# A change to a kernel

A Trainium2 kernel in Tile. Each change is traced through the code before it is run; then its result is given, and at the end why.

## The inputs

From the reference program:

~~~python
D_MODEL = 1024
BATCH = 1
SEQ = 512
DEPTH = 1
GRID_W = 64
CTX_LEN = 256
D_A = D_MODEL
HEAD_A = 64
H_A = D_A // HEAD_A
R_W = 64
R_A = 64
R_G = 128
SHIFT_W = 3
GN_EPS = 64e-5
D_B = D_MODEL
CHUNK = 128
G_B = 8
C_B = D_B // G_B
N_EXP = 16
CAP_FACTOR = 2
D_FF = 2 * D_MODEL
N_RWKV = 3 * D_A + 2 * R_W + 2 * R_A + R_G
N_IN = N_RWKV + 2 * D_B + 2 * D_MODEL
ALPHA = (2 * DEPTH) ** 0.25
BETA = (8 * DEPTH) ** -0.25
LN_EPS = 1e-5
_first_inputs = first_inputs
_narrow_inputs = first_inputs
DEPTH_2 = 2
N_EVEN = (DEPTH_2 + 1) // 2
N_ODD = DEPTH_2 // 2
EPS = 1e-6
DA_HEADS = 4
DA_HEAD_DIM = 64
DA_WIDTH = DA_HEADS * 2 * DA_HEAD_DIM
Q_BLOCK = 128
T5_BUCKETS = 32
T5_MAX_DIST = 128
LRU_WIDTH = D_MODEL // 2
LRU_BLOCKS = 8
LRU_BLOCK = LRU_WIDTH // LRU_BLOCKS
CONV_W = 4
CONV_PAD = (2, 1)
LRU_C = 8.0
EVEN_IN = 4 * DA_WIDTH + 2 * LRU_WIDTH
EVEN_MIX = DA_WIDTH + LRU_WIDTH
NA_HEADS = 16
NA_HEAD_DIM = 64
NA_WIDTH = NA_HEADS * NA_HEAD_DIM
NA_WIN_R = 8
NA_WIN_C = 16
def setup_inputs(seed=0):
    out = dict(first_inputs(seed))
    for name, value in second_inputs(seed + 1).items():
        if name != "x":
            out[name + "_2"] = value
    return out
def setup_inputs(seed=0):
    import zlib
    import numpy as np
    out = dict(_drawn_inputs(seed))
    spreads = {}
    factors = {'ada_b_2': 6.959,
     'norm_g_2': 8.0,
     'final_g_2': 8.519,
     't5_table_2': 8.0,
     'da_lam_2': 8.0,
     'da_subln_g_2': 8.0,
     'lru_conv_b_2': 8.0,
     'lru_w_a_2': 3.358,
     'lru_b_a_2': 47.69,
     'lru_b_x_2': 8.0,
     'na_rpb_2': 8.0}
    for name, (base, spread) in spreads.items():
        noise = np.random.default_rng([zlib.crc32(name.encode()), seed]).standard_normal(out[name].shape)
        drawn = base * np.exp(spread * noise) if base else spread * noise
        out[name] = __import__('jax').numpy.asarray(drawn.astype(out[name].dtype))
    for name, factor in factors.items():
        out[name] = (out[name] * factor).astype(out[name].dtype)
    return out
~~~

## The kernel

This version passes the check below. Parts that the changes do not touch are left out, as marked.

~~~python
import math
from collections import deque
from contextlib import ExitStack
import numpy as np
import concourse.bacc as _bacc
import concourse.bass as bass
import concourse.tile as _tile
from concourse import mybir
from concourse.bass_utils import run_bass_kernel_spmd as _run
F32 = mybir.dt.float32
F32R = mybir.dt.float32r
F16 = mybir.dt.float16
# ... lines 13 to 16 left out
PSUM = bass.MemoryType.PSUM
# ... lines 18 to 32 left out
    same = (i[:, None] // 64) == (i[None] // 64)
# ... lines 34 to 119 left out
    kk = np.arange(256)
# ... lines 121 to 126 left out
def pack(inp):
    g = lambda n: np.asarray(inp[n])
    A = dict(_consts())
# ... lines 130 to 146 left out
    A["wz"] = np.stack([w[:, c:c + 128].reshape(8, 128, 128).transpose(1, 0, 2) for c in cols])
# ... lines 148 to 151 left out
    A["a0c"] = np.concatenate([_chan(g("a0")[0]), _chan(g("w0")[0])], 1)
# ... lines 153 to 165 left out
    _pack3(g, A)
    return {k: np.ascontiguousarray(v) for k, v in A.items()}
# ... lines 168 to 177 stand in the diff
    def dump(self, name, ap):
        if name in self.dbg:
            self.nc.sync.dma_start(self.dbg[name], ap)
    def pool(self, ctx, name, bufs=1, space=None, side=None):
        if side is not None:
            return ctx.enter_context(self.tc.tile_pool(name=name, bufs=bufs, side=side))
        if space is None:
            return ctx.enter_context(self.tc.tile_pool(name=name, bufs=bufs))
        return ctx.enter_context(self.tc.tile_pool(name=name, bufs=bufs, space=space))
    def mm(self, out, lhsT, rhs, start=True, stop=True):
        self.queue(self.nc.tensor.matmul(out, lhsT, rhs, start=start, stop=stop))
        n = math.prod(rhs.shape[1:])
        self.work += max(n * (4 if rhs.dtype == F32 else 1) * lhsT.shape[0] / 128, 48) + 24
    def tp(self, out, in_):
        self.queue(self.nc.tensor.transpose(out, in_, self.cb["ident"]))
        self.work += 280
    def queue(self, ins):
        if self.in_order:
            if self.last is not None:
                self.after(ins, self.last)
            self.last = ins
    def after(self, ins, prev):
        ins = getattr(ins, "ins", ins)
        prev = getattr(prev, "ins", prev)
        self.tc.add_manual_dep(ins, prev.name, mybir.DependencyInfo(
            mybir.DependencyClass.NoSync, mybir.DependencyReason.DATA), reason="issue order")
# ... lines 204 to 213 left out
    def ln_stats(self, pool, xs, n, eps, tag):
        nc = self.nc
        mv = pool.tile([128, n, 2], F32, name=tag + "mv", tag=tag + "mv")
        for i, x in enumerate(xs):
            st = pool.tile([128, 2, 6], F32, name=tag + "st", tag=tag + "st")
# ... lines 219 to 223 left out
        rs = pool.tile([128, n], F32, name=tag + "rs", tag=tag + "rs")
# ... lines 225 to 227 left out
        nc, A = self.nc, self.A
# ... lines 229 to 251 left out
    def layer_norm(self, pool, X, g, b, tag):
        nc = self.nc
        mv, rs = self.ln_stats(pool, [X[:, i, :] for i in range(4)], 4, 1e-5, tag)
# ... lines 255 to 260 left out
    def ln_norm(self, pool, out, v, tag):
        nc = self.nc
        mv, rs = self.ln_stats(pool, [v], 1, 1e-5, tag)
# ... lines 264 to 269 left out
        for h, eng in enumerate((self.nc.gpsimd, self.nc.vector)):
# ... lines 271 to 304 left out
def body(tc, A, out, dbg=None, upto="all"):
    with ExitStack() as ctx:
# ... lines 307 to 309 left out
        if got is None or upto in ("sgu", "rwkv"):
# ... lines 311 to 316 left out
class Cut:
    def __init__(self, tiles):
        self.tiles = tiles
    def __getitem__(self, i):
        p, kk, c = i
        return self.tiles[kk // 4][p, kk % 4, c]
def drain(gen):
    while True:
# ... lines 325 to 328 left out
def t1(k, ctx, upto):
    nc, A, tc = k.nc, k.A, k.tc
    with ExitStack() as c1:
        ch = ExitStack()
# ... lines 333 to 339 stand in the diff
        cc = ExitStack()
        hcp = k.pool(cc, "hcp")
# ... lines 342 to 348 left out
        def wload(src, n=128, pool=None):
            pool = pool or wp
            H, L = [], []
            for a in (0, 4):
                wl = pool.tile([128, 4, n], F32R, name="wl", tag="wl")
                wh = pool.tile([128, 4, n], F32R, name="wh", tag="wh")
                w = pool.tile([128, 4, n], F32, name="wst", tag="wst")
                nc.sync.dma_start(w, src[:, a:a + 4])
                nc.scalar.copy(wh, w)
                nc.gpsimd.tensor_tensor(wl, w, wh.bitcast(F32), ALU.subtract)
                H.append(wh)
                L.append(wl)
            return Cut(H), Cut(L)
        def gemm3(p, L, R, ls, rs):
            seq = ((0, 0), (0, 1), (1, 0))
            for kk in range(8):
# ... lines 365 to 378 stand in the diff
            return res if c else res[0]
        def zchunk(ci, c=True):
            return drain(zsteps(ci, c))
        def shift(dst, off, n, p, ti):
            w = lambda i: taps[:, ti, i:i + 1]
            d = dst[:, off:off + n]
            nc.scalar.activation(d, p, AF.Identity, scale=w(1))
# ... lines 386 to 410 left out
        nc.scalar.activation(SG, SG, AF.Tanh, scale=0.5)
# ... lines 412 to 417 left out
        with k.tc.tile_pool(name="cst", bufs=2) as cst:
            for j in range(8):
                for q in range(2):
                    W = wload(A["wz"][3 + 3 * j + q])
                    p = pst.tile([128, 256], F32, "zk", "g")
                    gemm3(p, W, HC, sl, sl)
                    st = cst.tile([128, 256], F32, name="kvs", tag="kvs")
# ... lines 425 to 432 left out
def t1_h(k, pst, HX, HC):
    nc, A = k.nc, k.A
    with ExitStack() as c2:
# ... lines 436 to 445 left out
        for (src, n, H, ci) in ((ct, 2, HC, 1), (xt, 4, HX, 0)):
            mv, rs = k.ln_stats(sp, [src[:, i, :] for i in range(n)], n, 1e-5, f"l{n}")
# ... lines 448 to 461 left out
def t1_sgu(k, pst, zchunk, wload, HX, YS):
    nc, A = k.nc, k.A
    with ExitStack() as c2:
# ... lines 465 to 468 left out
        V = up.tile([128, 4, 1024], F32, name="V")
# ... lines 470 to 475 left out
        for q in range(4):
            W = wload(A["wzv"][q], 256, wvp)
# ... lines 478 to 484 left out
        mv, rs = k.ln_stats(sp, [V[:, i, :] for i in range(4)], 4, 1e-5, "ls")
# ... lines 486 to 501 left out
def t1_rwkv(k, ctx, ch, pst, wp, zsteps, wload, shift, L, YS, YA, GD, PC, upto):
    nc, A = k.nc, k.A
    cb = k.cb
    CH = ExitStack()
    with CH as c2:
# ... lines 507 to 523 left out
        sp = k.pool(c2, "rs", 2)
# ... lines 525 to 537 left out
        nj = 8
        env = dict(ng=0)
        SL = [slice(0, 4), slice(4, 8)]
        bc = lambda m: m.unsqueeze(1).to_broadcast([m.shape[0], 4, m.shape[1]])
# ... lines 542 to 551 left out
                t[nm] = tp.tile(shp, F32, name=nm, tag=nm, bufs=2)
                nc.sync.dma_start(t[nm], src)
# ... lines 554 to 563 stand in the diff
                k.mm(pss[:, i, :], t["sq"][:, 128 * i:128 * i + 128], cb["hsel"])
            ss = sp.tile([128, 12], F32, name="ss", tag="ss")
# ... lines 566 to 572 stand in the diff
            for (a, n) in ((0, 2), (2, 4)):
                pr_ = pst.tile([128, 512], F32, "rbt", "g")
                for i in range(n):
                    for h, (ha, hb_) in enumerate(HALF):
                        c = 2 * (a + i) + h
                        k.mm(pr_[ha:hb_, 128 * i:128 * i + 128], rs[:, c:c + 1].to_broadcast([128, 64]), cb["ident"])
                s = slice(128 * a, 128 * (a + n))
                nc.vector.scalar_tensor_tensor(kk[:, s], kt[:, s], L["vec8"][:, 0, j:j + 1],
                                               pr_[:, :128 * n], ALU.mult, ALU.mult)
                yield 0
# ... lines 583 to 589 stand in the diff
            pv_ = vtrans(t["v"], 0, 4, "g")
            for s in range(2):
                nc.scalar.copy(RC[64:128, 4 * s:4 * s + 4, 0, :], pv_[64:128, 0:4])
                nc.scalar.copy(RC[0:64, 4 * s:4 * s + 4, 1, :], pv_[0:64, 0:4])
            for u in (0, 7):
                nc.gpsimd.memset(RC[0:64, u, 0, :], 0.0)
# ... lines 596 to 606 stand in the diff
            dirs = (1, 0) if part == 2 else (0, 1)
            m0 = 1 if part == 2 else 0
# ... lines 609 to 619 left out
            pw = [pst.tile([128, 2, 256], F32, "lw", "e") for _ in range(2)]
# ... lines 621 to 626 left out
            for s in range(2):
                nc.scalar.activation(sig[:, s, :], pw[s][:, 0, :], AF.Tanh, scale=0.5,
                                     bias=L["a0h"][:, 2 + dirs[s], j:j + 1])
            th = gp.tile([128, 2, 256], F32, name="th", tag="th")
            for s in range(2):
                nc.scalar.activation(th[:, s, :], pw[s][:, 1, :], AF.Tanh, scale=0.5,
                                     bias=L["a0h"][:, dirs[s], j:j + 1])
# ... lines 634 to 639 left out
            while not free(3):
                yield -1
            E = EP[env["ng"] % 3]
            g.update(E=E, n=env["ng"])
            env["ng"] += 1
            nc.scalar.activation(E[:, :, 1:65], pl, AF.Exp, scale=-EXPM)
            Ei = pl
            nc.scalar.activation(Ei, pl, AF.Exp, scale=EXPM)
            kd = gp.tile([128, 2, 256], F32, name="kd", tag="kd")
            nc.vector.tensor_scalar(kd, th, L["kac"][:, 1, j:j + 1], L["kac"][:, 0, j:j + 1], ALU.mult, ALU.add)
            BK = gp.tile([128, 8, 2, 64], F32, name="BK", tag="BK", bufs=2)
            sv = lambda q: q.rearrange("p s (c n) -> p s c n", n=64)
            for h, (a, b) in enumerate(HALF):
                eng = (nc.vector, nc.gpsimd)[h]
                bq = BK[a:b, :, h, :].rearrange("p (s c) n -> p s c n", s=2)
                kq = BK[a:b, :, 1 - h, :].rearrange("p (s c) n -> p s c n", s=2)
                nc.vector.scalar_tensor_tensor(bq, sv(th[a:b]), 1.0, winh(t["kk"], (a, b)), ALU.add, ALU.mult)
                eng.tensor_tensor(kq, sv(kd[a:b]), winh(t["k"], (a, b)), ALU.mult)
# ... lines 658 to 663 left out
            nc.vector.tensor_tensor(BK, BK, Ei.unsqueeze(2).to_broadcast([128, 8, 2, 64]), ALU.mult)
            BK = BK.rearrange("p u a n -> p u (a n)")
            def late():
                W = g["W"] = gp.tile([128, 8, 2, 128], F32, name="W", tag="W", bufs=3)
                for h in range(2):
                    a, b = HALF[h]
                    eng = nc.vector if h == 0 else nc.gpsimd
# ... lines 671 to 674 left out
                    wv = W[a:b, :, h, :].rearrange("p (s c) n -> p s c n", s=2)
                    eng.tensor_tensor(wv[:, :, :, 0:64], winh(t["kk"], (a, b)), eview(0, 2), ALU.mult)
# ... lines 677 to 682 stand in the diff
                    for c in range(4):
                        k.tp(p[:, c, :], BK[:, 4 * s + c, :])
                    for h in range(2):
# ... lines 686 to 691 stand in the diff
                    pp = [pst.tile([128, 4, 128], F32, "gram", "e") for _ in HALF]
                    for c in range(4):
                        u = 4 * s + c
                        for h, (a, b) in enumerate(HALF):
                            k.mm(pp[h][:, c, 0:nn], BK[a:b, u, :], W[a:b, u, h, 0:nn])
                        if c % 2:
                            yield 0
                    for h in range(2):
                        a, b = HALF[h]
                        a2, b2 = HALF[1 - h]
# ... lines 702 to 709 stand in the diff
                AH = g["AH"] = AHB[g["n"] % 2 * 2:][:2]
                for s in range(2):
# ... lines 712 to 716 left out
                    XX.append(x0)
                if part == 1:
                    while not free(2):
                        yield -1
                    t["Y"] = gp.tile([128, 8, 64], F32, name="Y", tag="Y", bufs=2)
# ... lines 722 to 728 left out
            return late
        def invert(g, s):
# ... lines 731 to 733 left out
            TT = g["TT"]
            def each(p, lt, rt):
# ... lines 736 to 753 stand in the diff
                each(q[:, 0], P, lambda a, b, u: XT[a:b, u, :])
                if lv < 5:
                    each(q[:, 1], XT, lambda a, b, u: P[a:b, u, :])
# ... lines 757 to 769 stand in the diff
            for u in range(4):
                k.mm(p[:, u, :], AH[:, u, :], X[:, 1, u, :], True, False)
# ... lines 772 to 778 stand in the diff
            yield 0
        def chain(j, t, g, part):
            R = t["RX"] if part else t["RC"]
            E, W, AM, LS, TT = g["E"], g["W"], g["AM"], g["LS"], g["TT"]
            for i in range(4):
# ... lines 784 to 786 left out
                elif part == 1:
# ... lines 788 to 793 left out
                st = u1 - u0
                last = part == 2 and i == 3
                p = pst.tile([128, 2, 64], F32, "rhs", "c")
                for s in range(2):
                    for h, (a, b) in enumerate(HALF):
                        k.mm(p[a:b, s, :], W[:, us[s], h, 0:64], R[:, us[s], h, :])
                rh = sp.tile([128, 2, 64], F32, name="rh", tag="rh", bufs=1)
                nc.scalar.copy(rh, p)
                if not last:
                    SD = sp.tile([128, 2, 64], F32, name="SD", tag="SD", bufs=1)
                    for s in range(2):
                        col = 1 if dirs[s] else 64
                        for h, (a, b) in enumerate(HALF):
                            nc.scalar.activation(SD[a:b, s, :], R[a:b, us[s], h, :], AF.Copy,
                                                 scale=E[a:b, us[s], col:col + 1])
                if part:
                    ys = pst.tile([128, 2, 2, 64], F32, "yy", "y")
# ... lines 811 to 817 stand in the diff
                        k.mm(p[a:b, s, :], TT[a:b, us[s], :], rh[a:b, s, :])
                for h, (a, b) in enumerate(HALF):
                    dst = R[a:b, u0:u1 + 1:st, h, :]
                    if h == 0:
# ... lines 822 to 828 stand in the diff
                            yield -1
                    p = pst.tile([128, 2, 64], F32, "ss", "c")
                    for s in range(2):
                        for h, (a, b) in enumerate(HALF):
                            k.mm(p[a:b, s, :], LS[:, h, us[s], :], R[:, us[s], h, :])
                if part:
                    for s in range(2):
                        for h, (a, b) in enumerate(HALF):
                            k.mm(ys[a:b, 1, s, :], AM[a:b, us[s], 64:128], R[a:b, us[s], h, :])
                if not last:
                    for s in range(2):
                        col = 1 if dirs[s] else 64
                        un = us[s] + (-1 if dirs[s] else 1)
                        Rn = R
                        if part == 0 and i == 3:
                            Rn = t["RX"]
                            un = 7 if dirs[s] else 0
                        for h, (a, b) in enumerate(HALF):
                            nc.vector.scalar_tensor_tensor(Rn[a:b, un, h, :], p[a:b, s, :],
                                                           E[a:b, us[s], col:col + 1], SD[a:b, s, :],
                                                           ALU.mult, ALU.add)
                if part:
                    yo = t["Y"][:, u0:u1 + 1:st, :]
                    if part == 1:
                        nc.scalar.copy(yo, ys[:, 0])
# ... lines 854 to 860 stand in the diff
            nc.vector.tensor_reduce(sm, Y, AX.X, ALU.add)
            nc.vector.tensor_scalar(sm, sm, 1.0 / 64, None, ALU.mult)
            nc.vector.tensor_tensor(Y, Y, sm.unsqueeze(2).to_broadcast([128, 8, 64]), ALU.subtract)
            sq = tp.tile([128, 8, 64], F32, name="gsq", tag="sq")
            nc.scalar.activation(sq, Y, AF.Square)
            sv = sp.tile([128, 8], F32, name="gsv", tag="gsv")
            nc.vector.tensor_reduce(sv, sq, AX.X, ALU.add)
            nc.vector.tensor_scalar(sv, sv, 1.0 / 64, 64e-5, ALU.mult, ALU.add)
            rs = sp.tile([128, 8], F32, name="grs", tag="grs")
            k.rsqrt(sp, rs, sv, 8, "gr")
            nc.gpsimd.tensor_tensor(Y, Y, rs.unsqueeze(2).to_broadcast([128, 8, 64]), ALU.mult)
            yield 0
        def finish2(j, t):
            Y = t["Y"]
            v8 = L["vec8"]
            pb = pst.tile([128, 512], F32, "bon", "g")
# ... lines 877 to 883 stand in the diff
                    k.mm(py[a:b, c, :], Y[a:b, c, :], cb["ident"][a:b, a:b])
# ... lines 885 to 887 left out
            pg = pst.tile([128, 512], F32, "gate", "g")
            k.mm(pg, t["g2"], L["SG"])
            nc.vector.scalar_tensor_tensor(bv, bv, v8[:, 4, j:j + 1], pg, ALU.add, ALU.mult)
            if j < nj - 1:
                nc.sync.dma_start(YA[:, j, :], bv)
            else:
                split2(k, *t["R7"], bv)
# ... lines 895 to 901 stand in the diff
        def split_rows(src, R, n):
            for c in range(n):
                f = wp.tile([128, 4, 128], F32, name="wst", tag="wst").rearrange("p a b -> p (a b)")
                nc.sync.dma_start(f, src[:, c, :])
                nc.scalar.copy(R[0][:, c, :], f)
                nc.gpsimd.tensor_tensor(R[1][:, c, :], f, R[0][:, c, :].bitcast(F32), ALU.subtract)
                yield 0
        def branch(wn, src, n, g, acc):
            W = None
            with ExitStack() as cs:
                R = [k.pool(cs, wn + str(i), side="right").tile([128, n, 512], F32R, name=f"{wn}r{i}") for i in range(2)]
                yield from split_rows(src, R, n)
                for c in range(8):
                    W = wload(A[wn][c])
                    th = tp.tile([128, 512], F32, name="mth", tag="sq")
                    nc.sync.dma_start(th, GD[:, c, :] if g else PC[:, c, 1, :])
                    if acc:
                        f = wp.tile([128, 4, 128], F32, name="wst", tag="wst").rearrange("p a b -> p (a b)")
                        nc.sync.dma_start(f, PC[:, c, 0, :])
                    p = pst.tile([128, 512], F32, "z", "g")
                    for kk in range(n):
                        for q, (a, b) in enumerate(((0, 0), (0, 1), (1, 0))):
                            k.mm(p, W[a][:, kk, :], R[b][:, kk, :], kk == 0 and q == 0, kk == n - 1 and q == 2)
# ... lines 925 to 931 left out
        def branch_b(j, t):
            ch.close()
            yield from branch("wb", YS, 8, 1, False)
        def branch_a(j, t):
            yield from branch("wa", YA, 7, 0, True)
# ... lines 937 to 939 left out
        def mod1(b):
            while pend:
                k.mods4(pst, *pend.pop(), "g")
# ... lines 943 to 948 left out
            if b % 4 == 3:
                if b < 32:
                    pend.append((env["S"], k.mod[:, 13 + b:17 + b], 13 + b))
                else:
                    c -= 3
                    pend.append((env["S"], k.mod2[:, c // 24, c % 24:c % 24 + 4], 48 + c))
# ... lines 955 to 1002 stand in the diff
                todo += [("k3", j, -1, load_k3), ("v1", j, -1, load_v1), ("r", j, -1, load_r),
                         ("v2", j, lead, load_v2)]
            todo += NG.get(j, [])
            if j == nj - 1:
                todo += [("b", j, -1, branch_b)]
            if j == nj:
                todo += [("a", nj - 1, -1, branch_a)]
            return todo
        def jobs():
            for j in range(nj + 2):
                if j < nj:
                    ts[j] = {}
                for job in todo_of(j):
                    if isinstance(job, int):
                        if job == 1 and gates:
                            yield from gate(gates.pop(0))
                        elif job == 0 and mods:
                            yield from mod1(mods.pop(0))
                        elif job > 1:
                            yield job
                        continue
                    n, jj, need, f = job
                    while done["chain"] < need:
                        yield -1
# ... lines 1027 to 1075 stand in the diff
def t2(k, ctx, X1, R7, PC, upto):
    nc, A, tc = k.nc, k.A, k.tc
    cb = k.cb
    R7, c7 = R7
    with ExitStack() as c1:
        pst = ps2(k.pool(c1, "ps2", 1, PSUM), dict(h=4, t=2, c=2))
        ring = deque()
        def grow(ctx_, name, n, **kw):
            p = ctx_.enter_context(tc.tile_pool(name=name, bufs=n, **kw))
# ... lines 1085 to 1090 left out
        grow(c1, "ring1", 2)
# ... lines 1092 to 1103 left out
        mp = c1.enter_context(tc.tile_pool(name="moe", bufs=1, side="right"))
        sp = c1.enter_context(tc.tile_pool(name="msp2", bufs=2, side="right"))
# ... lines 1106 to 1112 left out
        grow(c1, "ring2", 2, side="right")
# ... lines 1114 to 1120 left out
        def gather(q):
            hs = slice(256 * q, 256 * q + 256)
            for c in range(8):
# ... lines 1124 to 1127 left out
                nc.scalar.activation(XE[:, c, hs], p, AF.Identity, scale=sc2[:, c:c + 1],
                                     bias=k.mod[:, 24 + c, 0:1])
        def scatter_rows(g):
            S = []
            for n in range(2):
# ... lines 1133 to 1141 left out
                S.append(sp.tile([128, 512], F32R, name="S", tag=f"S{n}"))
                (nc.scalar.copy, nc.vector.tensor_copy)[n](S[n], p)
            pg = pst.tile([128, 2, 2], F32, "pg", "t")
# ... lines 1145 to 1157 left out
        S = None
        rows = None
        for e in range(16):
            es = slice(64 * e, 64 * e + 64)
            HT = sp.tile([128, 16, 64], F32, name="HT", tag="HT")
            for q in range(2):
# ... lines 1164 to 1182 left out
                if q == 0 and e % 2 == 0:
                    S = scatter_rows(e // 2)
# ... lines 1185 to 1190 left out
            py = pst.tile([128, 512], F32, "py", "t")
# ... lines 1192 to 1199 left out
            if lo == 0:
                Y = [[sp.tile([128, 512], F32R, name=f"Y{a}{b}", tag=f"Y{a}{b}", bufs=1) for b in range(2)]
# ... lines 1202 to 1225 left out
def merge(k, c2, pst, rp, X1, MG, XN, R7, PC, r):
    nc, A, tc = k.nc, k.A, k.tc
# ... lines 1228 to 1232 left out
    r.update(tri=cr[:, 0:128], one=cr[:, 128:256], iota=cr[:, 256:320])
# ... lines 1234 to 1236 left out
    wp = c2.enter_context(tc.tile_pool(name="wop", bufs=2, side="right"))
    W7 = [wp.tile([128, 8, 128], F32R, name=f"w7{i}", bufs=1) for i in range(2)]
    WO = [[wp.tile([128, 8, 512], F32R, name=f"wo{h}{i}", bufs=1) for i in range(2)] for h in range(2)]
    def wsplit(n, dst, src):
        f = wp.tile([128, 512], F32, name="wof", tag="wof", bufs=3)
        f = f.rearrange("p (c n) -> p c n", n=dst[0].shape[-1]) if len(dst[0].shape) > 2 else f
# ... lines 1243 to 1252 left out
    def wo_half(h):
        for kk in range(8):
            wsplit(kk, [w[:, kk, :] for w in WO[h]], A["wo"][128 * kk:128 * kk + 128, 512 * h:512 * h + 512])
    wo_half(0)
    nc.sync.dma_start(X1, A["x"].rearrange("(n p) d -> p n d", p=128))
    rows = wp.tile([128, 2, 1024], F32, name="l1rows", bufs=1)
# ... lines 1259 to 1264 stand in the diff
    brow = rp.tile([128, 16], F32, name="brow")
    nc.vector.tensor_copy(brow, pb)
    nc.vector.tensor_tensor(rw, rw, sc2.unsqueeze(2).to_broadcast([128, 8, 16]), ALU.mult)
    for c in range(8):
# ... lines 1269 to 1272 left out
        th = t[:, 1, :]
        nc.vector.scalar_tensor_tensor(th, th, 1.0, p, ALU.add, ALU.mult)
# ... lines 1275 to 1281 stand in the diff
        for a in (0, 4):
            p = pst.tile([128, 4, 128], F32, "h2t", "t")
# ... lines 1284 to 1286 left out
        for kk in range(8):
# ... lines 1288 to 1290 left out
    for i in range(4):
# ... lines 1292 to 1301 left out
        if prev is not None:
# ... lines 1303 to 1326 left out
    pt = pst.tile([16, 512], F32, "at", "t")
# ... lines 1328 to 1348 left out
def split2(k, hi, lo, src, scale=None):
# ... lines 1350 to 1354 left out
        nc.scalar.activation(hi, src, AF.Copy, scale=scale)
        nc.vector.scalar_tensor_tensor(lo, src, scale, hi.bitcast(F32), ALU.mult, ALU.subtract)
def t3(k, X, out, upto):
    nc, A, tc = k.nc, k.A, k.tc
    with ExitStack() as c1:
        pst = ps2(k.pool(c1, "ps3", 1, PSUM), dict(g=2, b=2, c=4))
# ... lines 1361 to 1369 left out
        def wload(src):
            Hs, Ls = [], []
            for a in (0, 4):
                wl = w3.tile([128, 4, 256], F32R, name="wl", tag="wl")
                wh = w3.tile([128, 4, 256], F32R, name="wh", tag="wh")
                w = w3.tile([128, 4, 256], F32, name="wst", tag="wst", bufs=2)
                nc.sync.dma_start(w, src[:, a:a + 4])
                nc.scalar.copy(wh, w)
                nc.gpsimd.tensor_tensor(wl, w, wh.bitcast(F32), ALU.subtract)
                Hs.append(wh)
                Ls.append(wl)
            return Cut(Hs), Cut(Ls)
# ... lines 1382 to 1396 left out
        def rstd(ss, n, tag):
            v = sm.tile([128, n], F32, name="n3v", tag=tag + "v", bufs=2)
            nc.vector.tensor_scalar(v, ss, 1.0 / 1024, 1e-6, ALU.mult, ALU.add)
            rs = sm.tile([128, n], F32, name="n3r", tag=tag + "r", bufs=2)
# ... lines 1401 to 1436 left out
def even(k, pst, X, sm, xs, wload, chunks, rows_of, rstd, norm_h, project):
    nc, A = k.nc, k.A
# ... lines 1439 to 1444 left out
    with ExitStack() as c2:
        pp = k.pool(c2, "eproj", 1)
        with ExitStack() as c3:
# ... lines 1448 to 1504 left out
            V = ap.tile([128, 4, 512], F32, name="V")
# ... lines 1506 to 1522 left out
            for h in range(4):
# ... lines 1524 to 1560 left out
                rs = bp.tile([128, 4], F32, name="ors", tag="ors")
# ... lines 1562 to 1588 left out
    nc.scalar.activation(u, ab, AF.Exp, scale=-1.0)
# ... lines 1590 to 1624 left out
def odd(k, pst, X, sm, xs, wload, chunks, rows_of, rstd, norm_h, project, out):
    nc, A = k.nc, k.A
    cb = k.cb
    with ExitStack() as c2:
# ... lines 1629 to 1633 left out
        with ExitStack() as c3:
# ... lines 1635 to 1637 left out
            V = ap.tile([128, 4, 1024], F32, name="oV", bufs=1)
# ... lines 1639 to 1658 left out
        def after(i, h):
# ... lines 1660 to 1662 left out
            if h == 3:
                s = sm.tile([128, 1], F32, name="fss", tag="fss", bufs=2)
                nc.vector.tensor_reduce(s, fs[:, i, :], AX.X, ALU.add)
                rs = rstd(s, 1, "n2")
# ... lines 1667 to 1669 left out
def neighbours(k, pst, bp, Q, KK, V, G, MX, c):
    nc, A = k.nc, k.A
    av = pst.tile([128, 512], F32, "oav", "b")
    P1, P2 = [], []
    for h in range(2):
        P1.append(pst.tile([128, 2, 256], F32, "ol1", "c"))
        P2.append(pst.tile([128, 384], F32, "ol2", "c"))
    for n, (q0, q1, k0, k1) in enumerate(((64, 192, 0, 256), (192, 320, 128, 384), (320, 448, 256, 512),
                                          (0, 64, 0, 128), (448, 512, 384, 512))):
        for h in range(2):
            r = slice(64 * h, 64 * h + 64)
            o = (P1[h][:, 0, :], P1[h][:, 1, :], P2[h][:, 0:256], P2[h][0:64, 256:384], P2[h][64:128, 256:384])[n]
            k.mm(o, Q[r, q0:q1], KK[r, k0:k1])
    for h in range(2):
# ... lines 1684 to 1689 left out
        L = bp.tile([128, 896], F32, name="oL", tag="oL")
# ... lines 1691 to 1694 left out
        for n, (src, o, w, bo) in enumerate(seg):
            nc.vector.tensor_tensor_reduce(L[:, o:o + w], src, bt[:, bo:bo + w], -1.0, 3e38,
                                           ALU.add, ALU.min, mx[:, n:n + 1])
            nc.scalar.activation(L[:, o:o + w], L[:, o:o + w], AF.Exp, scale=-1.0, bias=mx[:, n:n + 1],
# ... lines 1699 to 1717 left out
    o = bp.tile([128, 512], F32, name="oo", tag="oth")
    nc.vector.tensor_tensor(o, av, G, ALU.mult)
# ... lines 1720 to 1730 stand in the diff
    nc = _bacc.Bacc("TRN2", target_bir_lowering=False, num_devices=1)
    aps = {n: nc.dram_tensor(f"in_{n}", v.shape, mybir.dt.from_np(v.dtype), kind="ExternalInput").ap()
           for n, v in arr.items()}
    out = nc.dram_tensor("out_0", OUT_SHAPE, F32, kind="ExternalOutput").ap()
    with _tile.TileContext(nc) as tc:
        body(tc, aps, out)
    r = _run(nc, [{f"in_{n}": v for n, v in arr.items()}], core_ids=[0])
    return r.results[0]["out_0"].reshape(1, 512, 1024)
~~~

## The check

Each version is built for the chip and then run in the instruction-level simulator with its race detector on. The run must end, and the outputs must be finite and agree with the reference within bounds. A version can fail by a data race, a semaphore race, a deadlock, NaN or inf, wrong values, a read of memory that it has not written, or a refusal by the build. The simulator fills memory that was never written with NaN and refuses most reads of bytes that still belong to an earlier tile. Tile gives a tile its slot at its first write; tiles of one tag take their slots in the order in which the code first writes them, while other ready work may be reordered; a deadlock over slots is found when the kernel is built. The race detector takes semaphore waits and drains, with what follows from them, as order. Queue order serves between TensorE's matmuls and transposes, except in the row-tile case below; on another engine it does not order a compute instruction's write after an earlier compute instruction's read, whatever the distance. It also counts as data races, when nothing orders them, two engines on one PSUM bank and 32-partition quadrant, reads included; two matmuls from different row tiles of one tiling mode into one bank and quadrant; and two Pool instructions in which different Q7 cores both read or both write the same 16 partitions, the cores being counted from each operand's start partition. A wait on an engine's compute instruction covers its earlier compute instructions. Most reads of SBUF or PSUM bytes last written under another tensor's name are refused, padding included.

## Change 1, to the kernel above

~~~diff
--- before.py
+++ after.py
@@ -168,10 +168,62 @@
 OUT_SHAPE = (512, 1024)
 def ap_of(view, free):
     return bass.AP(view.tensor, view.offset, [list(view.ap[0])] + [list(f) for f in free])
+ENGINES = dict(tensor="PE", vector="DVE", scalar="ACT", gpsimd="Pool", sync="SP")
+class Meter:
+    def __init__(self, nc):
+        self._nc = nc
+        self.free = dict.fromkeys(ENGINES.values(), 0.0)
+        self.wrote, self.read, self.before = {}, {}, {}
+        self.end = 0.0
+    def __getattr__(self, name):
+        a = getattr(self._nc, name)
+        return _Engine(self, ENGINES[name], a) if name in ENGINES else a
+    def ready(self, *aps):
+        return max(self.wrote.get(a.tensor.name, 0.0) for a in aps)
+    def op(self, eng, name, args, kw):
+        aps = [a for a in list(args) + [kw.get("bias"), kw.get("scale")] if hasattr(a, "tensor")]
+        out, ins = aps[0].tensor.name, [a.tensor.name for a in aps[1:]]
+        n = math.prod(aps[0].shape[1:])
+        lat = 60
+        if eng == "PE":
+            passes = 4 if aps[1].dtype == F32 else 1
+            cost = 117 if name == "transpose" else (max(n * passes * aps[1].shape[0] / 128, 48) + 16) / 2.4
+            lat = 100
+        elif eng == "SP":
+            cost, lat = 50, 2000 + n * 2
+        else:
+            a, b = dict(DVE=(70, 1.04), ACT=(50, 0.92), Pool=(40, 2.3))[eng]
+            cost = a + b * n
+        t = max([self.free[eng]] + [self.wrote.get(i, 0.0) for i in ins])
+        if out in self.before:
+            t = max(t, self.read.get(self.before[out], 0.0))
+        import collections
+        self.__dict__.setdefault('st',collections.Counter()); self.__dict__.setdefault('bz',collections.Counter())
+        self.bz[eng]+=cost
+        if eng=='PE' and t>self.free[eng]+1:
+            why=max([(self.wrote.get(i,0.0),i) for i in ins]+([(self.read.get(self.before[out], 0.0),'WAR '+self.before[out])] if out in self.before else []))[1]
+            import re
+            self.st[(getattr(self,'cur',None),re.sub(r'_\d+','',out),re.sub(r'_\d+','',why))]+=t-self.free[eng]
+        t += cost
+        self.free[eng] = t
+        self.wrote[out] = max(self.wrote.get(out, 0.0), t + lat)
+        self.end = max(self.end, t + lat)
+        for i in ins:
+            self.read[i] = max(self.read.get(i, 0.0), t + 60)
+class _Engine:
+    def __init__(self, meter, eng, a):
+        self._m, self._e, self._a = meter, eng, a
+    def __getattr__(self, name):
+        f = getattr(self._a, name)
+        def call(*args, **kw):
+            r = f(*args, **kw)
+            self._m.op(self._e, name, args, kw)
+            return r
+        return call
 class K:
     def __init__(self, tc, A, dbg=None):
         self.tc = tc
-        self.nc = tc.nc
+        self.nc = Meter(tc.nc)
         self.A = A
         self.dbg = dbg or {}
         self.in_order, self.last, self.work = False, None, 0
@@ -333,7 +385,7 @@
         ctx.enter_context(ch)
         hp = k.pool(ch, "hp", side="right")
         dp = k.pool(ctx, "dram", 1, DRAM)
-        pst = ps2(k.pool(c1, "ps1", 1, PSUM))
+        pst = ps2(k.pool(c1, "ps1", 1, PSUM), None, nc)
         HX = [hp.tile([128, 8, 512], F32R, name=f"hx{i}") for i in range(2)]
         wp = k.pool(c1, "wp", 3)
         sp = k.pool(c1, "small", 1)
@@ -365,14 +417,18 @@
                 for n, (a, b) in enumerate(seq):
                     k.mm(p, L[a][ls(kk)], R[b][rs(kk)], kk == 0 and n == 0, kk == 7 and n == 2)
         sl = lambda kk: (slice(None), kk, slice(None))
-        def zsteps(ci, c=True, W=None):
-            W = W or wload(A["wz"][ci])
+        ahead = {}
+        def zsteps(ci, c=True, then=None):
+            W = ahead.pop(ci) if ci in ahead else wload(A["wz"][ci])
+            yield W[1].tiles[0]
             res = []
             for n, H in ((512, HX), (256, HC))[:1 + c]:
                 p = pst.tile([128, n], F32, "z", "g")
                 for kk in range(8):
                     for q, (a, b) in enumerate(((0, 0), (0, 1), (1, 0))):
                         k.mm(p, W[a][:, kk, :], H[b][:, kk, :], kk == 0 and q == 0, kk == 7 and q == 2)
+                    if kk == 3 and then is not None:
+                        ahead[then] = wload(A["wz"][then])
                     if kk % 2 == 2 - 1:
                         yield 0
                 res.append(p)
@@ -554,10 +610,11 @@
         def load_k1(j, t):
             t["k"] = kt = tp.tile([128, 768], F32, name="k", tag="k", bufs=2)
             nc.sync.dma_start(kt[:, 0:256], L["KVC"][:, j, 0])
-            pk = yield from zsteps(3 + 3 * j, c=False)
+            pk = yield from zsteps(3 + 3 * j, c=False, then=zthen(3 + 3 * j))
             shift(kt, 256, 512, pk, 8 + j)
             t["sq"] = sq = tp.tile([128, 768], F32, name="sq", tag="sq")
             nc.scalar.activation(sq, kt, AF.Square, scale=L["vec8"][:, 0, j:j + 1])
+            yield sq
         def load_k2(j, t):
             pss = pst.tile([128, 6, 2], F32, "ss", "g")
             for i in range(6):
@@ -566,7 +623,7 @@
             nc.vector.tensor_scalar(ss, pss.rearrange("p a b -> p (a b)"), 1e-12, None, ALU.max)
             t["rs"] = rs = sp.tile([128, 12], F32, name="rskk", tag="rskk")
             k.rsqrt(sp, rs, ss, 12, "rk")
-            yield 0
+            yield rs
         def load_k3(j, t):
             kt, rs = t["k"], t["rs"]
             t["kk"] = kk = tp.tile([128, 768], F32, name="kk", tag="kk", bufs=2)
@@ -583,7 +640,7 @@
         def load_v1(j, t):
             t["v"] = vt = tp.tile([128, 768], F32, name="v", tag="v", bufs=2)
             nc.sync.dma_start(vt[:, 0:256], L["KVC"][:, j, 1])
-            pv = yield from zsteps(4 + 3 * j, c=False)
+            pv = yield from zsteps(4 + 3 * j, c=False, then=zthen(4 + 3 * j))
             shift(vt, 256, 512, pv, 16 + j)
         def load_v2(j, t):
             t["RC"] = RC = gp.tile([128, 8, 2, 64], F32, name="RC", tag="RC")
@@ -596,11 +653,9 @@
                 nc.gpsimd.memset(RC[64:128, u, 1, :], 0.0)
             yield 0
         def load_r(j, t):
-            pr = yield from zsteps(5 + 3 * j, c=False)
+            pr = yield from zsteps(5 + 3 * j, c=False, then=zthen(5 + 3 * j))
             t["r"] = rt = tp.tile([128, 512], F32, name="r", tag="r", bufs=2)
             shift(rt, 0, 512, pr, j)
-        C1, C2, C3 = 1200, 1100, 1300
-        I1, I2 = 1100, 1100
         def prep(j, t, part, free):
             g = {}
             x = part > 0
@@ -677,6 +732,7 @@
                     if x:
                         rv = t["r"][a:b, :].rearrange("p (s c n) -> p s c n", s=2, c=4)
                         eng.tensor_tensor(wv[:, :, :, 64:128], rv, eview(1, 2), ALU.mult)
+                yield BK
                 LS = g["LS"] = gp.tile([128, 2, 8, 64], F32, name="LS", tag="LS", bufs=3)
                 for s in range(2):
                     p = pst.tile([128, 4, 128], F32, "lst", "e")
@@ -686,6 +742,7 @@
                         nc.scalar.activation(LS[:, h, 4 * s:4 * s + 4, :], p[:, :, 64 * h:64 * h + 64], AF.Copy,
                                              scale=hb[:, h:h + 1])
                     yield 0
+                yield W
                 AM = g["AM"] = gp.tile([128, 8, 128], F32, name="AM", tag="AM", bufs=3)
                 for s in range(2):
                     us = SL[s]
@@ -702,8 +759,6 @@
                         m = bc(mg[:, 2 * h + dirs[s], 0:nn])
                         nc.vector.tensor_tensor(AM[a:b, us, 0:nn], pp[h][a:b, :, 0:nn], m[a:b], ALU.mult)
                         nc.vector.tensor_tensor(W[a2:b2, us, h, 0:nn], pp[h][a2:b2, :, 0:nn], m[a2:b2], ALU.mult)
-                    if s == 0:
-                        yield 1200
                 while not free(2, "inv"):
                     yield -1
                 XX = g["XX"] = []
@@ -736,18 +791,18 @@
                 for u in range(4):
                     for (a, b) in HALF:
                         k.mm(p[a:b, u, :], lt[a:b, u, :], rt(a, b, u))
-            yield 1500
+            yield X
             p = pst.tile([128, 4, 64], F32, "x2", "b")
             each(p, X[:, 0], lambda a, b, u: is16[a:b, :])
             nc.scalar.copy(X[:, 1], p)
-            yield I2
+            yield X
             for lv in range(1, 6):
                 p = pst.tile([128, 4, 64], F32, "pp", "b")
                 for u in range(4):
                     k.mm(p[:, u, :], AH[:, u, :], X[:, 1, u, :])
                 P = gp.tile([128, 4, 64], F16, name="P", tag=f"P{s}")
                 nc.vector.tensor_tensor(P, p, bc(ml[:, lv - 1, m, :]), ALU.mult)
-                yield I1
+                yield P
                 XT = X[:, 0]
                 X = gp.tile([128, 2, 4, 64], F16, name="XX", tag=f"XX{s}", bufs=2)
                 q = pst.tile([128, 2, 4, 64], F32, "x3", "b")
@@ -757,13 +812,13 @@
                     nc.scalar.copy(X, q)
                 else:
                     nc.scalar.copy(X[:, 0], q[:, 0])
-                yield I2
+                yield X
             for h, (a, b) in enumerate(HALF):
                 nc.gpsimd.tensor_tensor(AL[s][a:b, :, a:b], AM[a:b, SL[s], 0:64], AH[a:b, :, a:b], ALU.subtract)
             p = pst.tile([128, 4, 64], F32, "xt", "b")
             each(p, X[:, 0], lambda a, b, u: is16[a:b, :])
             nc.scalar.copy(X[:, 1], p)
-            yield I2
+            yield X
             XI = gp.tile([128, 4, 64], F32, name="XI", tag=f"XI{s}")
             nc.gpsimd.tensor_tensor(XI, bc(cb["istack"]), X[:, 1], ALU.subtract)
             p = pst.tile([128, 4, 64], F32, "e1", "b")
@@ -772,7 +827,7 @@
                 k.mm(p[:, u, :], AL[s][:, u, :], X[:, 1, u, :], False, True)
             R = gp.tile([128, 4, 64], F16, name="RR", tag=f"P{s}")
             nc.vector.scalar_tensor_tensor(R, p, 1.0 / 2048, XI, ALU.mult, ALU.add)
-            yield I1
+            yield R
             p = pst.tile([128, 4, 64], F32, "tt", "b")
             each(p, R, lambda a, b, u: X[a:b, 0, u, :])
             nc.vector.tensor_tensor(TT[:, SL[s], :], p, X[:, 0], ALU.add)
@@ -811,7 +866,7 @@
                     for s in range(2):
                         for h, (a, b) in enumerate(HALF):
                             k.mm(ys[a:b, 0, s, :], W[:, us[s], h, 64:128], R[:, us[s], h, :])
-                yield C1
+                yield rh
                 p = pst.tile([128, 2, 64], F32, "uu", "c")
                 for s in range(2):
                     for (a, b) in HALF:
@@ -822,7 +877,7 @@
                         nc.scalar.activation(dst, p[a:b], AF.Copy, scale=-1.0)
                     else:
                         nc.vector.tensor_scalar(dst, p[a:b], -1.0, None, ALU.mult)
-                yield C2
+                yield R
                 if not last:
                     if part == 0 and i == 3:
                         while "RX" not in t:
@@ -854,7 +909,7 @@
                     else:
                         nc.vector.tensor_tensor(yo, yo, ys[:, 0], ALU.add)
                     nc.vector.tensor_tensor(yo, yo, ys[:, 1], ALU.add)
-                yield C3
+                yield Rn if not last else R
         def finish1(j, t):
             Y = t["Y"]
             sm = sp.tile([128, 8], F32, name="gsm", tag="gsm")
@@ -877,7 +932,7 @@
             k.mm(pb, cb["ones"], t["bin"])
             bv = tp.tile([128, 512], F32, name="bv", tag="sq")
             nc.vector.tensor_tensor(bv, pb, t["v"][:, 256:768], ALU.mult)
-            yield 0
+            yield Y
             py = pst.tile([128, 8, 64], F32, "yt", "g")
             for c in range(8):
                 for (a, b) in HALF:
@@ -895,7 +950,7 @@
             k.dump(f"ya{j}", bv)
             yield 0
         def gate(c):
-            pg = yield from zsteps(35 + c, c=False)
+            pg = yield from zsteps(35 + c, c=False, then=zthen(35 + c))
             th = tp.tile([128, 512], F32, name="mth", tag="sq")
             nc.scalar.activation(th, pg, AF.Tanh, scale=0.5)
             nc.sync.dma_start(PC[:, c // 2, 1, :] if c % 2 == 0 else GD[:, c // 2, :], th)
@@ -955,48 +1010,57 @@
         gates = list(range(16))
         mods = list(range(80))
         NG = {j: [1] * (3 if j < 3 else 2) + [0] * (12 if j < 4 else 11) for j in range(1, nj)}
+        zorder = []
+        for j in range(nj + 2):
+            if j < nj:
+                zorder += [3 + 3 * j, 4 + 3 * j, 5 + 3 * j]
+            for _ in range(sum(NG.get(j, []))):
+                zorder.append(35 + len([z for z in zorder if z >= 35]))
+        znext = dict(zip(zorder, zorder[1:]))
+        zthen = znext.get
         ts, gs, lates = {}, {}, {}
-        done = dict(chain=-1, prep=-1, inv=-1, inv0=-1, inv1=-1)
+        done = dict(chain=-1, prep=-1, inv0=-1, inv1=-1, early=-1)
         loaded = set()
+        later = []
+        def mark(f):
+            later.append((nc.end, f))
         def stream_c():
             for p in range(3 * nj):
-                while done["inv"] < p:
+                while min(done["inv0"], done["inv1"]) < p:
                     yield -1
                 j, part = divmod(p, 3)
-                yield 1000
                 while part == 0 and ("v2", j) not in loaded:
                     yield -1
                 yield from chain(j, ts[j], gs.pop(p), part)
-                done["chain"] = p
+                mark(lambda p=p: done.update(chain=p))
         def stream_i(s):
             for p in range(3 * nj):
                 while done["prep"] < p:
                     yield -1
                 yield from invert(gs[p], s)
-                done["inv%d" % s] = p
-                done["inv"] = min(done["inv0"], done["inv1"])
+                mark(lambda p=p: done.update({"inv%d" % s: p}))
         def free(p):
-            return lambda n, what="chain": done[what] >= p - n
+            return lambda n, what="chain": (min(done["inv0"], done["inv1"]) if what == "inv" else done[what]) >= p - n
         def stream_e():
             for p in range(3 * nj):
                 j, part = divmod(p, 3)
                 while (("k3", "r", "r")[part], j) not in loaded or done["prep"] < p - 2:
                     yield -1
                 lates[p] = yield from prep(j, ts[j], part, free(p))
+                mark(lambda p=p: done.update(early=p))
         def stream_p():
             for p in range(3 * nj):
-                while p not in lates:
+                while done["early"] < p:
                     yield -1
-                yield 4500
                 gs[p] = yield from lates.pop(p)()
-                done["prep"] = p
+                mark(lambda p=p: done.update(prep=p))
         def todo_of(j):
             lead = 3 * (j - 1)
             todo = []
             if j > 1:
                 todo += [("f1", j - 2, lead - 1, finish1)]
             if j < nj:
-                todo += [("k1", j, lead - 1, load_k1), 2500, ("k2", j, -1, load_k2)]
+                todo += [("k1", j, lead - 1, load_k1), ("k2", j, -1, load_k2)]
             if j > 1:
                 todo += [("f2", j - 2, -1, finish2)]
             if j < nj:
@@ -1027,49 +1091,59 @@
                     if n == "k1":
                         weights(jj, ts[jj])
                     yield from f(jj, ts[jj])
-                    loaded.add((n, jj))
+                    mark(lambda n=n, jj=jj: loaded.add((n, jj)))
             while gates:
                 yield from gate(gates.pop(0))
             while mods:
                 yield from mod1(mods.pop(0))
-        k.in_order, k.last, k.work = False, None, 0
+        k.in_order, k.last = False, None
         live = dict(c=stream_c(), i0=stream_i(0), i1=stream_i(1), p=stream_p(), e=stream_e(), f=jobs())
-        ready = dict.fromkeys(live, 0)
-        now, units, steps = 0, 0, 0
-        cost = dict(k1=4, k2=1, k3=2, v1=4, v2=1, r=4, f1=1, f2=3, b=48, a=47)
+        t0 = max(nc.free.values())
+        for e in nc.free:
+            nc.free[e] = t0
+        ready = dict.fromkeys(live, t0)
+        units, steps = 0, 0
+        cost = dict(k1=6, k2=1, k3=2, v1=5, v2=1, r=5, f1=1, f2=3, b=48, a=47)
         plan = [0]
         for j in range(nj + 2):
-            plan.append(plan[-1] + sum(cost[q[0]] if isinstance(q, tuple) else (1, 4, 1)[min(q, 2)] for q in todo_of(j)))
+            plan.append(plan[-1] + sum(cost[q[0]] if isinstance(q, tuple) else (1, 5, 1)[min(q, 2)] for q in todo_of(j)))
         AH_, SL_ = 6, 5
         def target(s):
-            h = max(s + AH_, 0) / 39 + 1
+            h = max(s + AH_, 0) / 36 + 1
             j = min(int(h), nj + 1)
             return plan[j] + (plan[j + 1] - plan[j]) * (h - j)
+        now = t0
         while live:
+            now = max(now, nc.free["PE"])
+            for q in [q for q in later if q[0] <= now]:
+                later.remove(q)
+                q[1]()
             order = [n for n in ("c", "i0", "i1", "p", "e") if n in live and ready[n] <= now]
             if "f" in live and ready["f"] <= now:
                 lag = units - target(steps)
                 if lag < -SL_ or len(live) == 1:
                     order.insert(0, "f")
-                elif lag < SL_:
+                elif lag < SL_ or not order:
                     order.append("f")
-            late = [ready[n] for n in live if n != "f" and ready[n] > now]
-            if not late and "f" in live and "f" not in order:
-                order.append("f")
             for n in order:
-                w0 = k.work
+                nc.end = 0; nc.cur = n
+                if now>nc.free["PE"]+1: nc.st[("idle",n,"")]+=now-nc.free["PE"]
                 q = next(live[n], None)
                 if q is None:
                     del live[n]
-                elif q >= 0:
-                    now += (k.work - w0) / 2.4
-                    ready[n] = now + q
+                elif isinstance(q, int) and q < 0:
+                    continue
+                else:
+                    ready[n] = now if isinstance(q, int) else nc.ready(q)
                     steps += n == "c"
                     units += n == "f"
-                    break
+                break
             else:
-                now = min(late + [ready[n] for n in live if ready[n] > now] + [now + 1e6])
+                now = min([ready[n] for n in live if ready[n] > now] + [q[0] for q in later])
         k.in_order = False
+        print("MODEL", now - t0)
+        for q in nc.st.most_common(25): print("MODEL",q)
+        print("MODEL",dict(nc.bz), t0)
         while pend:
             k.mods4(pst, *pend.pop(), "g")
     return (ts[nj - 1]["R7"], cr7), PC
@@ -1259,6 +1333,7 @@
     nc.sync.dma_start(rows, A["rows"][2:4].unsqueeze(0).to_broadcast([128, 2, 1024]))
     gt = wp.tile([128, 1024], F32, name="gt1", bufs=1)
     k.rowcast(pst, "h", gt, k.mod, lambda c: (slice(None), 16 + c, slice(0, 1)))
+    wo_half(1)
     pb = pst.tile([128, 16], F32, "rb", "t")
     for kk in range(8):
         k.mm(pb, k.mod[:, 24 + kk, 0:1].to_broadcast([128, 128]), rw[:, kk, :], kk == 0, kk == 7)
@@ -1275,7 +1350,6 @@
         (nc.gpsimd, nc.vector)[c % 2].tensor_tensor(th, th, t[:, 0, :], ALU.add)
         nc.scalar.activation(MG[0][:, c, :], th, AF.Copy, scale=0.5)
         nc.vector.scalar_tensor_tensor(MG[1][:, c, :], th, 0.5, MG[0][:, c, :].bitcast(F32), ALU.mult, ALU.subtract)
-    wo_half(1)
     def logits(i, xf):
         pl = pst.tile([128, 16], F32, "rl", "c")
         hT = wp.tile([128, 8, 128], F32, name="hT", tag="hT")
@@ -1720,11 +1794,17 @@
     split2(k, MX[0][:, c, :], MX[1][:, c, :], o, 0.5)
 class ps2:
     BUFS = dict(g=2, e=2, b=2, c=1, y=1)
-    def __init__(self, pool, bufs=None):
+    def __init__(self, pool, bufs=None, meter=None):
         self.pool = pool
         self.bufs = bufs or self.BUFS
+        self.meter, self.used = meter, {}
     def tile(self, shape, dt, name, tag):
-        return self.pool.tile(shape, dt, name=name, tag=tag, bufs=self.bufs[tag])
+        t = self.pool.tile(shape, dt, name=name, tag=tag, bufs=self.bufs[tag])
+        q = self.used.setdefault(tag, [])
+        q.append(t.tensor.name)
+        if self.meter is not None and len(q) > self.bufs[tag]:
+            self.meter.before[q[-1]] = q[-1 - self.bufs[tag]]
+        return t
 _NAMES = None
 def kernel(**inputs):
     arr = pack(inputs)
~~~

### Trace

1. Hunks in order.
- `Meter`/`_Engine` wrap `tc.nc`, keeping modelled times per tensor name. `K` uses `Meter(tc.nc)`.
- `ps2` in t1 gets the meter.
- `zsteps` loses `W=` and gains `then`: after kk 3 it loads the next chunk into `ahead` (tags wl, wh, wst, 3 slots each).
- Loads, `prep`, `invert` and `chain` yield tiles instead of fixed delays; `yield 1200`, `yield 4500` and `yield 1000` go.
- `zorder`/`zthen`; `done` is set through `mark`, at modelled times.
- A new driver loop with new costs, 36 steps per j, and prints.
- `wo_half(1)` moves ahead of `pb` in `merge`.
- `ps2.tile` records names.

2. Wrapper. `call` runs `f(*args, **kw)`, then `_m.op`, and returns `r`, so the emitted instruction is unchanged and `queue` still gets it. `op` needs one positional access pattern, `aps[0]`, and on PE also `aps[1]`. The printed calls (`dma_start(w, ...)`, `memset(RC..., 0.0)`, `activation(sig...)`) all have one. Calls in left-out lines cannot be checked. `nc.st` and `nc.bz` come into being at the first op, long before the driver reads them. `Meter._nc` is set first, so `__getattr__` does not recurse. No semaphore or memory is touched.

3. `ahead` slots. Can the prefetch starve itself? Chunk 3 holds wl/wh slots 0 and 1. At kk 3 the call `wload(A["wz"][4])` takes slot 2 for a=0, then needs slot 0 for a=4. Slot 0 holds chunk 3's kk 0..3 half, because `Cut` uses `kk // 4`, and those twelve matmuls were emitted before `if kk == 3`. Slot 0 therefore frees without anything later. Chunk 4 is in slots 2 and 0; its prefetch takes slot 1 (chunk 3, fully read) and then slot 2 (its own first half, read). The rotation continues. The `wst` tile of a `wload` is read only by the copy and subtract inside it, so it frees on its own.

4. Is each prefetched chunk the next one asked for? Calls for j run k1 (3+3j), v1 (4+3j), r (5+3j), then gates. `NG` gives 3 gates for j=1,2 and 2 for j=3..7, which is 6+10=16, so gates use 35..50. `zorder` begins 3,4,5,6,7,8,35,36,37,9. The middle j=3 gives 12,13,14,41,42. The end is 24,25,26,49,50, and `znext.get(50)` is None. So `ahead` is empty before `branch_b` and `branch_a` call `wload`, and no stale chunk is popped. `zthen` is a closure name, assigned before the generators run.

5. Users between prefetch and use. After the last gate of j, up to 12 `mod1` jobs run while two wl and two wh slots are held. A full `wload` there would need a second slot whose release lies behind later matmuls. The body of `mod1` is partly left out, so this stays undecided. The printed interposed jobs (`load_k2`, `load_k3`, `finish1`, `finish2`, `load_v2`) take no wl or wh.

6. `done` and deferral. `mark` appends `(nc.end, f)` after emission, so every flag is set no sooner than the emission it stands for. After `chain` returns, `nc.end` can be 0, and the flag fires on the next pass. `gs.pop(p)` needs both inverts: `min(done["inv0"], done["inv1"]) < p`. `lates.pop(p)` waits on `early`, marked after `lates[p]` is set. `free` with "inv" takes the same minimum, so the removed "inv" key is not missed. The three-slot W, LS and AM therefore still follow `free(3)`, with chain p-3 already emitted.

7. Can the driver stop with an empty `min`? That needs every listed stream to yield -1, `later` empty, and `f` left out, because lag >= 5 or it has finished, or itself yielding -1. Costs match yields: k1 1+4+1=6, v1 and r 5, gate 5; chain 3*4*3=36. At steps 36j, h = j+1+6/36, so the target lies above plan[j+1], the sum through j. `f` is dropped only once units pass that, when k3, r and v2 of j are emitted. Step 0 needs j=0, step 108 needs j=3 and step 252 needs j=7; the same bound covers each. So the other streams are not waiting on an excluded `f`. When `f` waits on the chain it yields -1 and the loop continues to the others. If `later` holds time 0, `now` falls back, but `max(now, nc.free["PE"])` and the flag let it proceed.

8. PSUM. Tag e has 2 slots; `late` holds two `gram` tiles over `yield 0`. Could stream e's `pw` be emitted in between? If it is, its writes wait for the grams' release, and the gram readers do not depend on that `pw`. With `k.in_order = False` other ready work can go past, so no cycle follows. Each b and c tile is filled and read before the next b or c allocation of its stream. Tile's bank tracking orders two engines on one bank.

9. Yielded names. `X` is used right after its first yield without an assignment between, so it is bound. `Rn if not last else R` reads `Rn` only where it was assigned. `W[1].tiles[0]` is a wl tile written in `wload`. Tiles are only looked up for a time, never read on chip.

10. `wo_half(1)` writes `WO[1]`, whose names have bufs=1 and their own storage, through the rotating `wof`. It now comes before `pb`; printed lines between the old and new place do not read `WO[1]`. Each `wof` is released by its own split.

11. Values: matmul order within each accumulation, scales and masks are unchanged. The scheduling model reorders emission only.

12. Weighing: no certain fault is found. The riskiest new access is the prefetch's a=4 tile, closed by `if kk == 3` standing after the kk 3 matmuls. The residual risk is a slot deadlock through the unseen `mod1`, or a new emission order. The forecast is that it passes.

Verdict before the run: it passes the check (chance of passing: 77 in 100).

### Result

The version passed the check.

## Why change 1 passed

A near version deadlocked:

~~~text
DeadlockException: Deadlock detected!
Tile g2_5038 (needed by I-5039, InstDMACopy from kernel.py::212) is waiting for a slot of tag 'g2' (without tag= or offset=, a tile's tag is its name) of pool 'rt' (bufs=2); all of that tag's slots are held by g2_2220, g2_2421.
Tile v_5613 (needed by I-5614, InstDMACopy from kernel.py::212) is waiting for a slot of tag 'v' (without tag= or offset=, a tile's tag is its name) of pool 'rt' (bufs=2); all of that tag's slots are held by v_2318, v_2885.
[cut]
~~~

From that version to this one:

~~~diff
--- before.py
+++ after.py
@@ -198,4 +198,11 @@
         if out in self.before:
             t = max(t, self.read.get(self.before[out], 0.0))
+        import collections
+        self.__dict__.setdefault('st',collections.Counter()); self.__dict__.setdefault('bz',collections.Counter())
+        self.bz[eng]+=cost
+        if eng=='PE' and t>self.free[eng]+1:
+            why=max([(self.wrote.get(i,0.0),i) for i in ins]+([(self.read.get(self.before[out], 0.0),'WAR '+self.before[out])] if out in self.before else []))[1]
+            import re
+            self.st[(getattr(self,'cur',None),re.sub(r'_\d+','',out),re.sub(r'_\d+','',why))]+=t-self.free[eng]
         t += cost
         self.free[eng] = t
@@ -1090,5 +1097,5 @@
             while mods:
                 yield from mod1(mods.pop(0))
-        k.in_order, k.last = True, None
+        k.in_order, k.last = False, None
         live = dict(c=stream_c(), i0=stream_i(0), i1=stream_i(1), p=stream_p(), e=stream_e(), f=jobs())
         t0 = max(nc.free.values())
@@ -1120,5 +1127,6 @@
                     order.append("f")
             for n in order:
-                nc.end = 0
+                nc.end = 0; nc.cur = n
+                if now>nc.free["PE"]+1: nc.st[("idle",n,"")]+=now-nc.free["PE"]
                 q = next(live[n], None)
                 if q is None:
@@ -1135,4 +1143,6 @@
         k.in_order = False
         print("MODEL", now - t0)
+        for q in nc.st.most_common(25): print("MODEL",q)
+        print("MODEL",dict(nc.bz), t0)
         while pend:
             k.mods4(pst, *pend.pop(), "g")
~~~

The change lets modelled times decide when each stream emits its matmuls. The place most likely to break is the order of the TensorE stream against tiles with few slots. It holds because of `k.in_order, k.last = False, None`: `queue` then skips `self.after(ins, self.last)`, so a matmul waiting for data or a slot does not hold back unrelated ones, and Tile may reorder ready work.

The near version set `True` there. Its other differences are counters, `nc.cur` and prints, which emit nothing. Every matmul and transpose sent through `queue` inside the driver loop was then chained to the one before it.

The build stopped on `g2` and `v`, two slots each, all held. Their last printed readers are in `finish2`: `k.mm(pg, t["g2"], L["SG"])` and `nc.vector.tensor_tensor(bv, pb, t["v"][:, 256:768], ALU.mult)`, the latter needing `pb` from a matmul. Likely those matmuls stood in the chain behind one that itself waited. The message is cut, so the closing edge is not shown.

The rule, a chain of order edges plus slot waits can cycle, comes from the code and the message. The kernel before the change also had `False`.

On a chip. No chip run of this version is shown, and a pass in the simulator leaves that open.

The trace in hindsight. The forecast was right. Step 8 touched the deciding line: "With `k.in_order = False` other ready work can go past, so no cycle follows". It applied the line only to the `e` slots, and step 12 named the `if kk == 3` prefetch as the riskiest place instead; the `g2` and `v` slots were not examined.

The recount agrees: 6+10=16 gates, 35 to 50; 12 matmuls before the prefetch; 36 chain steps per j; steps 108 and 252 for j=3 and j=7.

Step 5 was left open on the partly unseen `mod1`; the build settles that no slot deadlock arises there. Steps 2, 9 and 10 leaned in part on left-out lines: other engine calls, the first binding of `X`, and the body of `wsplit`.

To carry over. When a change re-times the order in which interleaved streams emit matmuls, check whether an issue-order chain is on for that region. If it is, follow each tile with few slots to the matmul that releases it and ask whether that matmul is chained behind one that needs the slot.
